# A change to a kernel

A Trainium2 kernel in raw Bass. Each change is traced through the code before it is run; then its result is given, and at the end why.

## The inputs

From the reference program:

~~~python
D_MODEL = 1024
BATCH = 1
SEQ = 256
DEPTH = 4
DEC_BATCH = 8
DEC_SEQ = 1
PAST_LEN = 256
PAGE_SIZE = 128
N_MIXERS = 3
N_RET_LAYERS = (DEPTH + 2) // 3
N_POOL_LAYERS = (DEPTH + 1) // 3
N_ATT_LAYERS = DEPTH // 3
RET_HEADS = 4
RET_DK = D_MODEL // RET_HEADS
RET_DV = 2 * D_MODEL // RET_HEADS
RET_CHUNK = 128
RET_IN = 2 * RET_HEADS * RET_DK + 2 * RET_HEADS * RET_DV
POOL_WINDOWS = (2, 4, 8, 16)
POOL_GROUPS = len(POOL_WINDOWS)
POOL_GW = D_MODEL // POOL_GROUPS
POOL_PREV = max(POOL_WINDOWS) - 1
ATT_GROUPS = ((128, 1), (512, 4), (2048, 16))
ATT_HEADS = 16
ATT_DH = D_MODEL // ATT_HEADS
ATT_IN = len(ATT_GROUPS) * 3 * ATT_HEADS * ATT_DH
FFN_HIDDEN = ((8 * D_MODEL + 3 * 256 - 1) // (3 * 256)) * 256
NORM_EPS = 1e-6
GN_EPS = 1e-5
NEG_INF = -1e30
kernel_name = 'hybrid_retention_pool_dilated_decoder_step'
_drawn_inputs = setup_inputs
def setup_inputs(seed: int = 0) -> dict:
    key = jax.random.key(seed)
    ks = jax.random.split(key, 16)
    d = D_MODEL
    def nrm(k, shape, scale=1.0):
        return jax.random.normal(k, shape, jnp.float32) * scale
    wb = [min(w, PAST_LEN) for (w, _) in ATT_GROUPS]
    return {
        'x_prompt': nrm(ks[0], (BATCH, SEQ, d)),
        'x_sample': nrm(ks[1], (DEC_BATCH, DEC_SEQ, d)),
        'state_ret': nrm(ks[2], (N_RET_LAYERS, DEC_BATCH, RET_HEADS, RET_DK, RET_DV)),
        'state_pool': nrm(ks[3], (N_POOL_LAYERS, DEC_BATCH, POOL_PREV, d)),
        'cache_kv_g0': nrm(ks[4], (N_ATT_LAYERS, DEC_BATCH, wb[0], 2, ATT_HEADS, ATT_DH)),
        'cache_kv_g1': nrm(ks[5], (N_ATT_LAYERS, DEC_BATCH, wb[1], 2, ATT_HEADS, ATT_DH)),
        'cache_kv_g2': nrm(ks[6], (N_ATT_LAYERS, DEC_BATCH, wb[2], 2, ATT_HEADS, ATT_DH)),
        'norm_gains': 1.0 + nrm(ks[7], (DEPTH, 4, d), 0.05),
        'w_in_ret': nrm(ks[8], (N_RET_LAYERS, d, RET_IN), d ** -0.5),
        'w_out_ret': nrm(ks[9], (N_RET_LAYERS, RET_HEADS * RET_DV, d), (RET_HEADS * RET_DV) ** -0.5),
        'w_grp_pool': nrm(ks[10], (N_POOL_LAYERS, POOL_GROUPS, POOL_GW, POOL_GW), POOL_GW ** -0.5),
        'scale_pool': 1.0 + nrm(ks[11], (N_POOL_LAYERS, d), 0.1),
        'w_in_attn': nrm(ks[12], (N_ATT_LAYERS, d, ATT_IN), d ** -0.5),
        'w_out_attn': nrm(ks[13], (N_ATT_LAYERS, d, d), d ** -0.5),
        'w_ffn_in': nrm(ks[14], (DEPTH, d, 2 * FFN_HIDDEN), d ** -0.5),
        'w_ffn_out': nrm(ks[15], (DEPTH, FFN_HIDDEN, d), FFN_HIDDEN ** -0.5),
    }
def setup_inputs(seed=0):
    import zlib
    import numpy as np
    out = dict(_drawn_inputs(seed))
    spreads = {}
    factors = {}
    for name, (base, spread) in spreads.items():
        noise = np.random.default_rng([zlib.crc32(name.encode()), seed]).standard_normal(out[name].shape)
        drawn = base * np.exp(spread * noise) if base else spread * noise
        out[name] = __import__('jax').numpy.asarray(drawn.astype(out[name].dtype))
    for name, factor in factors.items():
        out[name] = (out[name] * factor).astype(out[name].dtype)
    return out
~~~

## The kernel

This version passes the check below. Parts that the changes do not touch are left out, as marked.

~~~python
from contextlib import ExitStack
import numpy as np
import concourse.bass as bass
from concourse import mybir
F32 = mybir.dt.float32
F32R = mybir.dt.float32r
ALU = mybir.AluOpType
ACT = mybir.ActivationFunctionType
AX = mybir.AxisListType
P = 128
D = 1024
SEQ = 256
DECB = 8
T = SEQ + DECB
KD = D // P
DEPTH = 4
FFN = 2816
KF = FFN // P
# ... lines 19 to 25 left out
UC = 256
UMAX = 8 * UC
RAW = 3
SPL = 3
FO_K = ((0, 6), (6, 11), (11, 17), (17, 22))
N_SUB = 2 * DEPTH
# ... lines 32 to 82 left out
def trunk(nc, io):
    (x_prompt, x_sample, state_ret, state_pool, cache0, cache1, cache2, gains_d, w_in_ret, w_out_ret,
     w_grp, scale_pool, w_in_attn, w_out_attn, w_ffn_in, w_ffn_out, t_base, t_ret, t_pool, t_att,
     y_prompt, y_sample, ret_p, ret_s, pool_p, pool_s, kv0_p, kv0_s, kv1_p, kv1_s, kv2_p, kv2_s) = io
# ... lines 87 to 90 left out
    where = {}
    for sub in range(N_SUB):
# ... lines 93 to 126 left out
    NU = len(units)
    size = [int(np.prod(u.shape[1:])) for u in units]
    on_pool = []
    for sub in range(N_SUB):
        end = where[sub + 1, "in"] if sub + 1 < N_SUB else NU
        whole = sub % 2 == 0 and sub // 2 % 3 == 0
        after = sub % 2 == 1 and sub // 2 % 3 == 0
        on_pool += [u % 2 == 1 or (whole and n >= 2) or (after and n < 2)
                    for n, u in enumerate(range(where[sub, "in"], end))]
    lo_count = [sum(on_pool[v] == on_pool[u] for v in range(u + 1)) for u in range(NU)]
    pair_at = {}
    npair = 0
    for sub in range(N_SUB):
# ... lines 140 to 142 left out
        elif sub // 2 % 3 == 0:
            npair += 24
        elif sub // 2 % 3 == 2:
            npair += 36
        pair_at[sub, "out"] = npair
# ... lines 148 to 153 stand in the diff
    with ctx:
        def sb(name, shape, dt=F32, stack=ctx):
            return stack.enter_context(nc.sbuf_tensor(name, shape, dt))
        def sem(name):
            return ctx.enter_context(nc.semaphore(name))
        acc = ctx.enter_context(nc.psum_tensor("acc", [P, 4, 512], F32))
        mix = ctx.enter_context(nc.psum_tensor("mix", [P, 4, 512], F32))
        raw = sb("raw", [P, RAW, UMAX])
        w_hi = sb("w_hi", [P, SPL, UMAX], F32R)
        w_lo = sb("w_lo", [P, SPL, UMAX], F32R)
        xT = sb("xT", [P, KD, T])
        y = sb("y", [P, KD, T])
        sq = sb("sq", [P, KD, T])
        g_hi = sb("g_hi", [P, KD, T], F32R)
        g_lo = sb("g_lo", [P, KD, T], F32R)
        tbase = sb("tbase", [P, 2 * P + 2])
        gains = sb("gains", [P, KD, 17])
# ... lines 171 to 176 stand in the diff
            h_hi = sb("h_hi", [P, KF, T], F32R, s)
            h_lo = sb("h_lo", [P, KF, T], F32R, s)
# ... lines 179 to 182 left out
        with ExitStack() as s:
            ro_hi = sb("ro_hi", [P, 16, T], F32R, s)
            ro_lo = sb("ro_lo", [P, 16, T], F32R, s)
# ... lines 186 to 224 left out
            rows_out = sb("rows_out", [P, 2, D], F32, s)
            srows_out = sb("srows_out", [DECB, D], F32, s)
# ... lines 227 to 236 left out
        dP, dst = sq[0:32, 6, 0:UC], sq[0:32, 7, 2 * P:2 * P + 4]
# ... lines 238 to 246 left out
        def scores_in(i):
            wide_bank = mix[:, 2:4, :] if i <= 24 else acc[:, 2 * (i % 2):2 * (i % 2) + 2, :]
            return wide_bank.rearrange("p b n -> p (b n)")
        dbias = tatt[:, 9 * P:9 * P + 2 * AH].rearrange("p (x h) -> p x h", x=2)
# ... lines 251 to 257 stand in the diff
        ao_hi_ready, ao_lo_ready = sem("ao_hi_ready"), sem("ao_lo_ready")
        stat, std_ready, rstd_ready = sem("stat"), sem("std_ready"), sem("rstd_ready")
        x_new, g_hi_ready, g_lo_ready = sem("x_new"), sem("g_hi_ready"), sem("g_lo_ready")
        x_squared, pre_summed = sem("x_squared"), sem("pre_summed")
# ... lines 262 to 296 left out
        q_staged = sem("q_staged")
        qb_done, qb_read, ds_ready, ds_turned, dmax_ready, dp_exp, dp_ready, dpt_done, dpt_ready, dpv_done, \
# ... lines 299 to 305 stand in the diff
            def cache_part(quad, kv):
                buf, landed = ((kc, kc_in), (vc, vc_in))[kv]
                cols = slice(quad * UC, (quad + 1) * UC)
                v0 = cache0[0].rearrange("b w t h e -> w b t (h e)")[:, :, kv, cols]
                sp.dma_start(buf[:, :, 0, :], v0).then_inc(landed, 16)
                v1 = cache1[0].rearrange("b (w s) t h e -> w b s t (h e)", s=4)[:, :, 0, kv, cols]
                sp.dma_start(buf[0:64, :, 1, :], v1).then_inc(landed, 16)
                v2 = cache2[0].rearrange("b (w s) t h e -> w b s t (h e)", s=16)[:, :, 0, kv, cols]
                sp.dma_start(buf[64:80, :, 1, :], v2).then_inc(landed, 16)
            for u in range(NU):
                n = u - where[ATT_SUB, "in"]
                if n in (18, 27, 36):
                    sp.wait_ge(qb_read, 8 * (n // 9 - 1))
                    cache_part(n // 9 - 1, 0)
                if n in (22, 31, 40):
                    sp.wait_ge(dpv_read, 2 * ((n - 4) // 9 - 1))
                    cache_part((n - 4) // 9 - 1, 1)
                if u >= RAW:
                    v = u - RAW
                    sp.wait_ge(lo_by_pool if on_pool[v] else lo_by_dve, lo_count[v])
# ... lines 326 to 331 stand in the diff
            def hi(u):
                if u >= NU:
                    return
                act.wait_ge(raw_landed[u % RAW], 16 * (u // RAW + 1))
                if u >= SPL:
                    act.wait_ge(unit_done, u - SPL + 1)
# ... lines 338 to 365 stand in the diff
            sqf = sq[:, :, :].rearrange("p k t -> p (k t)")
            act.dma_start(sqf[0:DECB, 0:D], x_sample.rearrange("b s d -> (b s) d")).then_inc(in_x, 16)
            act.dma_start(sqf[0:16, D:2 * D], gains_d.rearrange("l g d -> (l g) d")).then_inc(in_x, 16)
            act.dma_start(sqf[16:17, D:2 * D], scale_pool).then_inc(in_x, 16)
            hi(0)
            hi(1)
            def ret_mixer(sub):
                r = ret_subs.index(sub)
                u0 = where[sub, "in"]
                if r:
                    act.wait_ge(unit_done, u0)
# ... lines 377 to 390 left out
                def sample_out(gh, par):
                    act.wait_ge(qs_done, 8 * (gh + 1))
                    A(oT[:, par, :, SEQ:T], mix[:, 0, 0:32].rearrange("p (v b) -> p v b", v=4), ACT.Copy,
                      scale=1.0 / 16).then_inc(os_ready, 1)
                def gn_square(gh):
                    act.wait_ge(gn_cent, gh + 1)
                    A(gsq[:], oT[:, gh % 2], ACT.Square).then_inc(gn_sq, 1)
                def gn_sqrt(gh):
                    act.wait_ge(gn_var, gh + 1)
                    A(gstd[:], mix[:, 0, 0:T], ACT.Sqrt, bias=eps_gn, scale=1.0 / RDV).then_inc(gn_std, 1)
                def ro_split(gh):
                    act.wait_ge(gn_out, gh + 1)
                    h = gh % RH
                    A(ro_hi[:, 4 * h:4 * h + 4, :], oT[:, gh % 2], ACT.Copy).then_inc(ro_hi_ready, 1)
                for h in range(RH):
                    gh, par = RH * r + h, h % 2
                    ub = u0 + 6 * h
                    pb = pair_at[sub, "in"] + 6 * h
                    for s in range(6):
                        if s >= 4:
                            act.wait_ge(acc_read, pb + s + 1)
                            g2 = gT[:, par, 2 * (s - 4):2 * (s - 4) + 2, :]
# ... lines 413 to 419 stand in the diff
                            act.wait_ge(tk_done, gh + 1)
                            A(k_row, mix[0:DECB, 2, 0:RDK], ACT.Copy).then_inc(krow_ready, 1)
                            if h == 0:
                                act.wait_ge(tab_ret, 16 * (r + 1))
                            A(kz[:], mix[:, 1, :].rearrange("p (c k) -> p c k", c=2), ACT.Copy,
                              scale=zeta[:, h:h + 1]).then_inc(kz_ready, 1)
                        if h and s == 3:
                            sample_out(gh - 1, 1 - par)
                        if s == 4:
# ... lines 429 to 436 left out
                            A(k_stack[32:40, :], k_row, ACT.Copy).then_inc(k_stack_hi, 1)
# ... lines 438 to 460 left out
                uo = where[sub, "out"]
# ... lines 462 to 477 left out
            def ffn(sub):
                lay = sub // 2
                u0, uo = where[sub, "in"], where[sub, "out"]
# ... lines 481 to 487 stand in the diff
                    act.wait_ge(hid_ready, n + 1)
                    A(h_hi[:, 2 * j:2 * j + 2, :], hid[:, j % 2], ACT.Copy).then_inc(h_hi_ready, 1)
                for p in range(4):
                    for j in range(4):
                        hi(uo + 4 * p + j + 2)
                    post_square(sub, p)
                post_std(sub)
            def pool_mixer(sub):
                u0 = where[sub, "out"]
# ... lines 497 to 516 left out
            def att_mixer(sub):
# ... lines 518 to 564 left out
                def scaled(i):
                    n = 3 * P * (i % 2 + 1)
                    act.wait_ge(rl_ready, i + 1)
                    A(sc[i % 2][:, 0:n], sc[i % 2][:, 0:n], ACT.Copy, scale=rl[:, i % 2:i % 2 + 1])\
                        .then_inc(p_ready, 1)
# ... lines 570 to 574 left out
                def decode(quad, s):
# ... lines 576 to 578 left out
                    if s <= 3:
# ... lines 580 to 583 left out
                        A(qsel[:].rearrange("p b (j r) -> p (b j) r", j=8),
                          tatt[:, at:at + 16].unsqueeze(2).broadcast_to([P, 16, 16]), ACT.Copy).then_inc(qsel_ready, 1)
# ... lines 586 to 599 left out
                def ao_hi(k):
# ... lines 601 to 607 stand in the diff
                        scaled(round_at(n - 1))
# ... lines 609 to 647 left out
            for sub in range(N_SUB):
# ... lines 649 to 651 left out
                elif sub == POOL_SUB:
                    pool_mixer(sub)
                elif sub == ATT_SUB:
# ... lines 655 to 671 stand in the diff
            steps = [0]
            def mark(ins):
                steps[0] += 1
                ins.then_inc(dve_step, 1)
                return steps[0]
            def link(ins):
                dve.wait_ge(dve_step, mark(ins))
            def wide(ap, n):
                return ap.unsqueeze(1).broadcast_to([ap.shape[0], n, ap.shape[-1]])
            def lo(u):
                if u >= NU or on_pool[u]:
                    return
                dve.wait_ge(hi_split, u + 1)
                TT(w_lo[:, u % SPL, 0:size[u]], raw[:, u % RAW, 0:size[u]],
# ... lines 686 to 741 stand in the diff
                def one_key(n):
# ... lines 743 to 827 left out
                uo = where[sub, "out"]
                for p in range(4):
                    post_evac(sub, p, uo + (2, 3, 5, 7)[p])
            def ffn(sub):
                lay = sub // 2
# ... lines 833 to 839 stand in the diff
                    dve.wait_ge(unit_done, u0 + 2 * j + 2)
                    if n:
                        dve.wait_ge(hid_ready, n)
                    TT(up[:], pair_bank(p0 + 2 * j + 1), wide(rstd_pre[:], 2), ALU.mult).then_inc(acc_read, 1)
                    dve.wait_ge(acc_read, p0 + 2 * j + 2)
# ... lines 845 to 847 left out
                    TT(hid[:, j % 2], up[:], silu_gate[:, j % 2], ALU.mult).then_inc(hid_ready, 1)
# ... lines 849 to 852 left out
            def pool_mixer(sub):
                u0 = where[sub, "out"]
# ... lines 855 to 883 left out
            def att_mixer(sub):
# ... lines 885 to 936 left out
                def decode_end(q, s):
                    if s == 5:
                        dve.wait_ge(dp_exp, q + 1)
                        link(nc.vector.reciprocal(dst[:, 2:3], dst[:, 1:2]))
                        TS(dP, dP, dst[:, 2:3], None, ALU.mult).then_inc(dp_ready, 1)
                    if s >= 7:
                        t = s - 7
                        dve.wait_ge(dpv_done, 2 * q + t + 1)
                        for half in range(2):
                            a = 64 * half
                            src = mix[a:a + 64, 3, 320 + 32 * t:352 + 32 * t].rearrange("p (b h) -> p b h", h=4)
                            ins = nc.vector.tensor_copy(y[a:a + 64, 2 * q + t, SEQ:T], src[:, :, 2 * t + half])
                        ins.then_inc(dpv_read, 1)
                def ao_lo(k):
                    dve.wait_ge(ao_hi_ready, k + 1)
                    TT(g_lo[:, k, :], y[:, k, :], g_hi[:, k, :].bitcast(F32), ALU.subtract).then_inc(ao_lo_ready, 1)
                for n in range(36):
                    quad, s = n // 9, n % 9
                    if quad:
# ... lines 956 to 962 stand in the diff
                    dve.wait_ge(unit_done, u0 + n + 1)
                    if kind == 0:
                        STT(aq[:, par, g], pair_bank(p0 + n), ADH ** -0.5, wide(rstd_pre[:], 2),
                            ALU.mult, ALU.mult).then_inc(acc_read, 1)
                    else:
                        TT(ak[:, par, g] if kind == 1 else av, pair_bank(p0 + n),
                           wide(rstd_pre[:], 2), ALU.mult).then_inc(acc_read, 1)
                    if s == 7:
                        dve.wait_ge(acc_read, p0 + n)
                        if quad:
                            dve.wait_ge(qr_turned, quad)
                        nc.vector.tensor_copy(qstage.rearrange("p t (g b) -> p g t b", g=3),
                                              aq[:, par, :, :, SEQ:T]).then_inc(q_staged, 1)
# ... lines 976 to 995 left out
                for p in range(4):
# ... lines 997 to 1003 stand in the diff
                    pool_mixer(sub)
                elif sub == ATT_SUB:
                    att_mixer(sub)
# ... lines 1007 to 1012 stand in the diff
            def lo(u):
                if u >= NU or not on_pool[u]:
                    return
                pool.wait_ge(hi_split, u + 1)
                TT(w_lo[:, u % SPL, 0:size[u]], raw[:, u % RAW, 0:size[u]],
                   w_hi[:, u % SPL, 0:size[u]].bitcast(F32), ALU.subtract).then_inc(lo_by_pool, 1)
            def ret_mixer(sub):
                r = ret_subs.index(sub)
                u0 = where[sub, "in"]
                if r:
                    pool.wait_ge(unit_done, u0)
# ... lines 1024 to 1078 left out
        def _(pe):
            MM, TR = nc.tensor.matmul, nc.tensor.transpose
            def proj(u, pair, x_hi, x_lo, ks, first=True, last=True, ready=None, at=0,
                     done=True, between=()):
                between = dict(enumerate(between))
                def part_over(j, k):
                    if k == len(ks) - 1 and ready is None and between.get(j):
                        between[j]()
                pe.wait_ge(hi_split, u + 1)
                if first and pair >= 2:
                    pe.wait_ge(acc_read, pair - 1)
                order = [(t, k) for t in range(2) for k in range(len(ks))]
                if ready is not None:
                    order = [(t, k) for k in range(len(ks)) for t in range(2)]
                for t, k in order:
                    if ready is not None and t == 0:
                        ready(ks[k])
                    o = (at + k) * UC + t * P
                    out, wh = acc[:, 2 * (pair % 2) + t, 0:T], w_hi[:, u % SPL, o:o + P]
                    MM(out, wh, x_hi[:, ks[k], :], start=first and k == 0, stop=False)
                    MM(out, wh, x_lo[:, ks[k], :], start=False, stop=False)
                    part_over(t, k)
                pe.wait_ge(lo_by_pool if on_pool[u] else lo_by_dve, lo_count[u])
                for t, k in order:
                    o = (at + k) * UC + t * P
                    ins = MM(acc[:, 2 * (pair % 2) + t, 0:T], w_lo[:, u % SPL, o:o + P], x_hi[:, ks[k], :],
                             start=False, stop=last and k == len(ks) - 1)
                    if t == 0:
# ... lines 1107 to 1116 stand in the diff
                        pe.wait_ge(*wait)
# ... lines 1118 to 1127 stand in the diff
            pe.wait_ge(in_tab, 16)
            pe.wait_ge(in_x, 64)
            for k in range(KD):
# ... lines 1131 to 1137 left out
            def ret_mixer(sub):
                r = ret_subs.index(sub)
                u0 = where[sub, "in"]
# ... lines 1141 to 1169 left out
                def gn_variance(gh):
                    pe.wait_ge(gn_cent, gh + 1)
                    column_sums([(gsq[:, 0, :], (gn_sum2, gh + 1)), (gsq[:, 1, :], None)], gn_var)
                for h in range(RH):
                    gh, par = RH * r + h, h % 2
                    ub, pb = u0 + 6 * h, pair_at[sub, "in"] + 6 * h
# ... lines 1176 to 1185 stand in the diff
                                pe.wait_ge(o_ready, 2 * gh)
                            for c in range(2):
                                for kt in range(2):
                                    ins = MM(mix[:, 1, c * P:(c + 1) * P], rk[:, kt, c * P:(c + 1) * P],
# ... lines 1190 to 1217 left out
                        if s == 5:
# ... lines 1219 to 1244 left out
                            pe.sem_inc(s1_done, 1)
                uo, po = where[sub, "out"], pair_at[sub, "out"]
                first_half, pieces = list(range(8)), (list(range(8, 12)), list(range(12, 16)))
                pe.wait_ge(ro_lo_ready, RH * r + 2)
                for p in range(2):
                    n = 24 + 4 * p
                    proj(uo + p, po + p, ro_hi, ro_lo, first_half, last=False,
                         between=(lambda: sample(n), lambda: sample(n + 1), lambda: sample(n + 2)))
# ... lines 1253 to 1257 left out
                proj(uo + 3, po + 1, ro_hi, ro_lo, pieces[0], first=False, last=False, done=False)
                gn_variance(RH * r + 3)
                pe.wait_ge(ro_lo_ready, RH * r + 4)
                for p in range(2):
# ... lines 1262 to 1282 stand in the diff
                n = DECB * PREV
                for k in range(KD):
                    ins = TR(mix[:, 1 + k // 4, (k % 4) * n:(k % 4 + 1) * n], prev[:, k * P:(k + 1) * P],
                             ident[0:n, 0:n])
# ... lines 1287 to 1289 left out
                for bank in range(4):
                    for k in range(4):
                        a, b = (SEQ - PREV, SEQ) if bank < 2 else (SEQ, T)
                        ins = TR(mix[0:b - a, bank, k * P:(k + 1) * P], xn[:, 4 * (bank % 2) + k, a:b], ident)
# ... lines 1294 to 1300 stand in the diff
                turned, scored = [0], [0]
                def banks_free():
# ... lines 1303 to 1317 left out
                def turn_rows(m):
                    quad, g, kind = m // 9, m % 9 // 3, m % 3
                    src = ak[:, quad % 2, g] if kind == 1 else av
# ... lines 1321 to 1405 left out
                    pe.wait_ge(ao_lo_ready, k + 1)
# ... lines 1407 to 1415 stand in the diff
                        decode_read(quad - 1, s)
# ... lines 1417 to 1435 left out
                proj(uo, po, g_hi, g_lo, [0, 1, 2, 3], last=False, ready=ao_wait, done=False)
# ... lines 1437 to 1444 stand in the diff
                elif sub == POOL_SUB:
                    pool_mixer(sub)
                elif sub == ATT_SUB:
                    att_mixer(sub)
# ... lines 1449 to 1463 stand in the diff
_OUTS = [(1, SEQ, D), (DECB, 1, D), (2, 1, RH, RDK, RDV), (2, DECB, RH, RDK, RDV), (1, 1, PREV, D),
# ... lines 1465 to 1481 left out
~~~

## The check

Each version is built for the chip and then run in the instruction-level simulator with its race detector on. The run must end, and the outputs must be finite and agree with the reference within bounds. A version can fail by a data race, a semaphore race, a deadlock, NaN or inf, wrong values, a read of memory that it has not written, or a refusal by the build. The simulator fills memory that was never written with NaN and refuses most reads of bytes that still belong to an earlier tile. The race detector takes semaphore waits and drains, with what follows from them, as order. Queue order serves between TensorE's matmuls and transposes, except in the row-tile case below; on another engine it does not order a compute instruction's write after an earlier compute instruction's read, whatever the distance. It also counts as data races, when nothing orders them, two engines on one PSUM bank and 32-partition quadrant, reads included; two matmuls from different row tiles of one tiling mode into one bank and quadrant; and two Pool instructions in which different Q7 cores both read or both write the same 16 partitions, the cores being counted from each operand's start partition. A wait on an engine's compute instruction covers its earlier compute instructions. Most reads of SBUF or PSUM bytes last written under another tensor's name are refused, padding included.

## Change 1, to the kernel above

~~~diff
--- before.py
+++ after.py
@@ -148,6 +148,10 @@
         npair += 4
     ret_subs = [s for s in range(0, N_SUB, 2) if s // 2 % 3 == 0]
     POOL_SUB, ATT_SUB = 2, 4
+    def out_end(sub):
+        return where[sub + 1, "in"] if sub + 1 < N_SUB else NU
+    def x_at(sub, k):
+        return 5 * sub + (1, 2, 3, 3, 4, 4, 5, 5)[k]
     def gbase(sub):
         return KD * (sub - (1 if sub > POOL_SUB else 0))
     ctx = ExitStack()
@@ -171,6 +175,7 @@
         std = sb("std", [P, T])
         rstd_post = sb("rstd_post", [P, T])
         rstd_pre = sb("rstd_pre", [P, T])
+        warm = sb("warm", [P, 1])
         ident, ones = tbase[:, 0:P], tbase[:, P:2 * P]
         eps_rms, eps_gn = tbase[:, 2 * P:2 * P + 1], tbase[:, 2 * P + 1:2 * P + 2]
         with ExitStack() as s:
@@ -251,7 +256,7 @@
         in_x, in_tab = sem("in_x"), sem("in_tab")
         raw_landed = [sem(f"raw_landed{i}") for i in range(RAW)]
         hi_split, lo_by_dve, lo_by_pool = sem("hi_split"), sem("lo_by_dve"), sem("lo_by_pool")
-        unit_done, acc_read = sem("unit_done"), sem("acc_read")
+        unit_done, half_done, acc_read = sem("unit_done"), sem("half_done"), sem("acc_read")
         init_turned, init_read = sem("init_turned"), sem("init_read")
         dve_step = sem("dve_step")
         y_squared, y_gained, post_summed = sem("y_squared"), sem("y_gained"), sem("post_summed")
@@ -299,7 +304,8 @@
             dpv_read = (sem("qb_done"), sem("qb_read"), sem("ds_ready"), sem("ds_turned"), sem("dmax_ready"),
                         sem("dp_exp"), sem("dp_ready"), sem("dpt_done"), sem("dpt_ready"), sem("dpv_done"),
                         sem("dpv_read"))
-        fin_turned, fin_ready, stored = sem("fin_turned"), sem("fin_ready"), sem("stored")
+        fin_turned, fin_by_act, fin_by_dve, stored = (
+            sem("fin_turned"), sem("fin_by_act"), sem("fin_by_dve"), sem("stored"))
         block = ctx.enter_context(nc.Block())
         @block.sync
         def _(sp):
@@ -326,6 +332,14 @@
                 k = units[u].shape[1]
                 sp.dma_start(raw[:, u % RAW, 0:k * UC].rearrange("p (k n) -> p k n", k=k), units[u])\
                     .then_inc(raw_landed[u % RAW], 16)
+            for half in range(2):
+                cols = slice(512 * half, 512 * half + 512)
+                sp.wait_ge(fin_by_act, 2 * half + 2)
+                sp.dma_start(y_sample.rearrange("b s d -> (b s) d")[:, cols], srows_out[:, cols]).then_inc(stored, 16)
+                sp.wait_ge(fin_by_dve, half + 1)
+                sp.dma_start(y_prompt[0].rearrange("(c p) d -> p c d", p=P)[:, :, cols], rows_out[:, :, cols])\
+                    .then_inc(stored, 16)
+            sp.wait_ge(stored, 64)
         @block.scalar
         def _(act):
             A = nc.scalar.activation
@@ -338,28 +352,46 @@
                 A(w_hi[:, u % SPL, 0:size[u]], raw[:, u % RAW, 0:size[u]], ACT.Copy).then_inc(hi_split, 1)
             def pre_norm(sub):
                 kind = 0 if sub % 2 == 0 else 2
+                for j in range(4):
+                    if sub != POOL_SUB:
+                        for k in (2 * j, 2 * j + 1):
+                            act.wait_ge(x_new, x_at(sub, k))
+                            A(g_hi[:, k, :], xT[:, k, :], ACT.Copy,
+                              scale=gains[:, k, 4 * (sub // 2) + kind:4 * (sub // 2) + kind + 1])\
+                                .then_inc(g_hi_ready, 1)
+                    act.wait_ge(x_new, x_at(sub, 2 * j + 1))
+                    A(sq[:, 2 * j:2 * j + 2, :], xT[:, 2 * j:2 * j + 2, :], ACT.Square).then_inc(x_squared, 1)
                 if sub != POOL_SUB:
-                    for k in range(KD):
-                        act.wait_ge(x_new, 4 * sub + k // 2 + 1)
-                        A(g_hi[:, k, :], xT[:, k, :], ACT.Copy,
-                          scale=gains[:, k, 4 * (sub // 2) + kind:4 * (sub // 2) + kind + 1])\
-                            .then_inc(g_hi_ready, 1)
-                act.wait_ge(x_new, 4 * sub + 4)
-                A(sq[:], xT[:], ACT.Square).then_inc(x_squared, 1)
+                    hi(where[sub, "in"] + 2)
                 act.wait_ge(stat, 2 * sub + 1)
                 A(std[:], mix[:, 0, 0:T], ACT.Sqrt, bias=eps_rms, scale=1.0 / D).then_inc(std_ready, 1)
-            def post_square(sub, p):
-                act.wait_ge(acc_read, pair_at[sub, "out"] + p + 1)
-                A(sq[:, 2 * p:2 * p + 2, :], y[:, 2 * p:2 * p + 2, :], ACT.Square).then_inc(y_squared, 1)
-                act.wait_ge(y_squared, 4 * sub + p + 1)
+            def post_gain(sub, p):
+                kind = 1 if sub % 2 == 0 else 3
                 for k in (2 * p, 2 * p + 1):
-                    kind = 1 if sub % 2 == 0 else 3
                     ins = A(y[:, k, :], y[:, k, :], ACT.Copy,
                             scale=gains[:, k, 4 * (sub // 2) + kind:4 * (sub // 2) + kind + 1])
                 ins.then_inc(y_gained, 1)
+            def post_square(sub, p):
+                pair = pair_at[sub, "out"] + p
+                if p < 3:
+                    act.wait_ge(acc_read, pair + 1)
+                    A(sq[:, 2 * p:2 * p + 2, :], y[:, 2 * p:2 * p + 2, :], ACT.Square).then_inc(y_squared, 1)
+                    act.wait_ge(y_squared, 5 * sub + p + 1)
+                    post_gain(sub, p)
+                else:
+                    A(warm[:], eps_rms, ACT.Sqrt)
+                    for t in range(2):
+                        if t == 0:
+                            act.wait_ge(half_done, sub + 1)
+                        else:
+                            act.wait_ge(unit_done, out_end(sub))
+                        A(sq[:, 6 + t, :], acc[:, 2 * (pair % 2) + t, 0:T], ACT.Square,
+                          scale=gains[:, 6 + t, 16:17] if sub == POOL_SUB else 1.0).then_inc(y_squared, 1)
             def post_std(sub):
                 act.wait_ge(stat, 2 * sub + 2)
                 A(std[:], mix[:, 0, 0:T], ACT.Sqrt, bias=eps_rms, scale=1.0 / D).then_inc(std_ready, 1)
+                act.wait_ge(acc_read, pair_at[sub, "out"] + 4)
+                post_gain(sub, 3)
             act.dma_start(tbase[:], t_base).then_inc(in_tab, 16)
             act.dma_start(y[:, :, :].rearrange("p k t -> p (k t)")[:, 0:2 * D].rearrange("p (c d) -> p c d", c=2),
                           x_prompt[0].rearrange("(c p) d -> p c d", p=P)).then_inc(in_x, 16)
@@ -413,7 +445,8 @@
                             A(g2, g2, ACT.Silu).then_inc(g_silu, 1)
                         if h and s < 4:
                             st_move(8 * (h - 1) + 2 * s)
-                        hi(ub + s + 2)
+                        if h or s:
+                            hi(ub + s + 2)
                         if h and s < 4:
                             st_move(8 * (h - 1) + 2 * s + 1)
                         if s == 3:
@@ -481,7 +514,8 @@
                 p0 = pair_at[sub, "in"]
                 for j in range(KF // 2):
                     n = (KF // 2) * lay + j
-                    hi(u0 + 2 * j + 2)
+                    if j:
+                        hi(u0 + 2 * j + 2)
                     act.wait_ge(acc_read, p0 + 2 * j + 1)
                     A(silu_gate[:, j % 2], gate[:, j % 2], ACT.Silu).then_inc(silu_done, 1)
                     hi(u0 + 2 * j + 3)
@@ -601,7 +635,8 @@
                     A(g_hi[:, k, :], y[:, k, :], ACT.Copy).then_inc(ao_hi_ready, 1)
                 for n in range(36):
                     quad, s = n // 9, n % 9
-                    hi(u0 + n + 2)
+                    if n:
+                        hi(u0 + n + 2)
                     if quad:
                         decode(quad - 1, s)
                     if round_at(n - 1) is not None:
@@ -655,17 +690,12 @@
                     att_mixer(sub)
                 else:
                     ret_mixer(sub)
-            for j in range(6):
-                act.wait_ge(fin_turned, j + 1)
-                half = slice((j % 2) * 512, (j % 2) * 512 + 512)
-                if j < 4:
-                    A(rows_out[:, j // 2, half], mix[:, j, :], ACT.Copy).then_inc(fin_ready, 1)
-                else:
-                    A(srows_out[:, half], acc[0:DECB, j - 4, :], ACT.Copy).then_inc(fin_ready, 1)
-            act.wait_ge(fin_ready, 6)
-            act.dma_start(y_prompt[0].rearrange("(c p) d -> p c d", p=P), rows_out[:]).then_inc(stored, 16)
-            act.dma_start(y_sample.rearrange("b s d -> (b s) d"), srows_out[:]).then_inc(stored, 16)
-            act.wait_ge(stored, 32)
+            for half in range(2):
+                cols = slice(512 * half, 512 * half + 512)
+                act.wait_ge(fin_turned, 3 * half + 1)
+                A(rows_out[:, 0, cols], mix[:, half, :], ACT.Copy).then_inc(fin_by_act, 1)
+                act.wait_ge(fin_turned, 3 * half + 3)
+                A(srows_out[:, cols], acc[0:DECB, half, :], ACT.Copy).then_inc(fin_by_act, 1)
         @block.vector
         def _(dve):
             TT, TS, STT = nc.vector.tensor_tensor, nc.vector.tensor_scalar, nc.vector.scalar_tensor_tensor
@@ -686,56 +716,91 @@
                    w_hi[:, u % SPL, 0:size[u]].bitcast(F32), ALU.subtract).then_inc(lo_by_dve, 1)
             def pair_bank(pair):
                 return acc[:, 2 * (pair % 2):2 * (pair % 2) + 2, 0:T]
-            def rest(sub):
+            def g_rest(sub, k):
+                if sub == N_SUB or sub == POOL_SUB:
+                    return
                 kind = 0 if sub % 2 == 0 else 2
+                dve.wait_ge(g_hi_ready, gbase(sub) + k + 1)
+                STT(g_lo[:, k, :], xT[:, k, :],
+                    gains[:, k, 4 * (sub // 2) + kind:4 * (sub // 2) + kind + 1],
+                    g_hi[:, k, :].bitcast(F32), ALU.mult, ALU.subtract).then_inc(g_lo_ready, 1)
+            def pre_sum(sub):
+                dve.wait_ge(x_squared, 4 * sub + 2)
+                link(TT(sq[:, 0:2, :], sq[:, 0:2, :], sq[:, 2:4, :], ALU.add))
+            def pre_rest(sub):
+                dve.wait_ge(x_squared, 4 * sub + 3)
+                TT(sq[:, 0:2, :], sq[:, 0:2, :], sq[:, 4:6, :], ALU.add).then_inc(pre_summed, 1)
                 if sub != POOL_SUB:
-                    for k in range(KD):
-                        dve.wait_ge(g_hi_ready, gbase(sub) + k + 1)
-                        STT(g_lo[:, k, :], xT[:, k, :],
-                            gains[:, k, 4 * (sub // 2) + kind:4 * (sub // 2) + kind + 1],
-                            g_hi[:, k, :].bitcast(F32), ALU.mult, ALU.subtract).then_inc(g_lo_ready, 1)
-                dve.wait_ge(x_squared, sub + 1)
-                link(TT(sq[:, 0:4, :], sq[:, 0:4, :], sq[:, 4:8, :], ALU.add))
-                TT(sq[:, 0:2, :], sq[:, 0:2, :], sq[:, 2:4, :], ALU.add).then_inc(pre_summed, 1)
+                    lo(where[sub, "in"] + 2)
                 dve.wait_ge(std_ready, 2 * sub + 1)
                 link(nc.vector.reciprocal(rstd_pre[:], std[:]))
             def post_evac(sub, p, u):
                 if p == 3:
-                    dve.wait_ge(y_squared, 4 * sub + 3)
+                    dve.wait_ge(y_squared, 5 * sub + 3)
                     TT(sq[:, 0:2, :], sq[:, 0:2, :], sq[:, 4:6, :], ALU.add).then_inc(post_summed, 1)
                 pair = pair_at[sub, "out"] + p
-                dve.wait_ge(unit_done, u + 1)
-                if sub == POOL_SUB:
-                    TS(y[:, 2 * p, :], acc[:, 2 * (pair % 2), 0:T], gains[:, 2 * p, 16:17], None, ALU.mult)
-                    TS(y[:, 2 * p + 1, :], acc[:, 2 * (pair % 2) + 1, 0:T], gains[:, 2 * p + 1, 16:17], None,
-                       ALU.mult).then_inc(acc_read, 1)
+                if p == 3:
+                    dve.wait_ge(half_done, sub + 1)
+                else:
+                    dve.wait_ge(unit_done, u + 1)
+                if p == 3 or sub == POOL_SUB:
+                    for t in range(2):
+                        if p == 3 and t == 1:
+                            dve.wait_ge(unit_done, u + 1)
+                        dst, src = y[:, 2 * p + t, :], acc[:, 2 * (pair % 2) + t, 0:T]
+                        if sub == POOL_SUB:
+                            ins = TS(dst, src, gains[:, 2 * p + t, 16:17], None, ALU.mult)
+                        else:
+                            ins = nc.vector.tensor_copy(dst, src)
+                    ins.then_inc(acc_read, 1)
                 else:
                     nc.vector.tensor_copy(y[:, 2 * p:2 * p + 2, :], pair_bank(pair)).then_inc(acc_read, 1)
-                if p == 1 or p == 2:
-                    dve.wait_ge(y_squared, 4 * sub + 2)
                 if p == 2:
+                    dve.wait_ge(y_squared, 5 * sub + 2)
                     link(TT(sq[:, 0:2, :], sq[:, 0:2, :], sq[:, 2:4, :], ALU.add))
             def post_update(sub):
                 dve.wait_ge(std_ready, 2 * sub + 2)
                 link(nc.vector.reciprocal(rstd_post[:], std[:]))
-                scaled = {}
-                for p in range(5):
-                    if p < 4:
-                        yp = y[:, 2 * p:2 * p + 2, :]
-                        dve.wait_ge(y_gained, 4 * sub + p + 1)
-                        scaled[p] = mark(TT(yp, yp, wide(rstd_post[:], 2), ALU.mult))
-                    if p:
-                        q = slice(2 * p - 2, 2 * p)
-                        dve.wait_ge(dve_step, scaled[p - 1])
-                        TT(xT[:, q, :], xT[:, q, :], y[:, q, :], ALU.add).then_inc(x_new, 1)
-                dve.wait_ge(x_new, 4 * (sub + 2))
+                nxt = sub + 1
+                done = {}
+                def scaled(a, b):
+                    dve.wait_ge(y_gained, 4 * sub + a // 2 + 1)
+                    done[a] = mark(TT(y[:, a:b, :], y[:, a:b, :], wide(rstd_post[:], b - a), ALU.mult))
+                def added(a, b):
+                    dve.wait_ge(dve_step, done[a])
+                    TT(xT[:, a:b, :], xT[:, a:b, :], y[:, a:b, :], ALU.add).then_inc(x_new, 1)
+                scaled(0, 1)
+                added(0, 1)
+                scaled(1, 2)
+                g_rest(nxt, 0)
+                added(1, 2)
+                scaled(2, 4)
+                g_rest(nxt, 1)
+                added(2, 4)
+                scaled(4, 6)
+                g_rest(nxt, 2)
+                g_rest(nxt, 3)
+                added(4, 6)
+                scaled(6, 8)
+                g_rest(nxt, 4)
+                g_rest(nxt, 5)
+                added(6, 8)
+                if nxt < N_SUB:
+                    pre_sum(nxt)
+                    g_rest(nxt, 6)
+                    g_rest(nxt, 7)
+                    pre_rest(nxt)
             for k in range(KD):
                 dve.wait_ge(init_turned, k + 1)
                 nc.vector.tensor_copy(gains[:, k, :], mix[:, k % 4, T:T + 17])
                 nc.vector.tensor_copy(xT[:, k, :], mix[:, k % 4, 0:T]).then_inc(init_read, 1)
             dve.wait_ge(init_read, KD)
-            dve.sem_inc(x_new, 4)
+            dve.sem_inc(x_new, 5)
             lo(0)
+            for k in range(KD):
+                g_rest(0, k)
+            pre_sum(0)
+            pre_rest(0)
             def ret_mixer(sub):
                 r = ret_subs.index(sub)
                 u0 = where[sub, "in"]
@@ -833,7 +898,8 @@
                 u0, uo, p0 = where[sub, "in"], where[sub, "out"], pair_at[sub, "in"]
                 for j in range(KF // 2):
                     n = (KF // 2) * lay + j
-                    lo(u0 + 2 * j + 2)
+                    if j:
+                        lo(u0 + 2 * j + 2)
                     dve.wait_ge(unit_done, u0 + 2 * j + 1)
                     TT(gate[:, j % 2], pair_bank(p0 + 2 * j), wide(rstd_pre[:], 2), ALU.mult).then_inc(acc_read, 1)
                     lo(u0 + 2 * j + 3)
@@ -956,7 +1022,8 @@
                         decode(quad - 1, s)
                     if round_at(n - 1) is not None:
                         inverse(round_at(n - 1))
-                    lo(u0 + n + 2)
+                    if n:
+                        lo(u0 + n + 2)
                     if quad:
                         decode_end(quad - 1, s)
                     par, g, kind = quad % 2, s // 3, s % 3
@@ -997,7 +1064,6 @@
                     lo(uo + p + 2)
                     post_evac(sub, p, uo + p)
             for sub in range(N_SUB):
-                rest(sub)
                 if sub % 2:
                     ffn(sub)
                 elif sub == POOL_SUB:
@@ -1007,6 +1073,10 @@
                 else:
                     ret_mixer(sub)
                 post_update(sub)
+            for half in range(2):
+                dve.wait_ge(fin_turned, 3 * half + 2)
+                nc.vector.tensor_copy(rows_out[:, 1, 512 * half:512 * half + 512], mix[:, 2 + half, :])\
+                    .then_inc(fin_by_dve, 1)
         @block.gpsimd
         def _(pool):
             TT = nc.gpsimd.tensor_tensor
@@ -1107,10 +1177,45 @@
                         part_over(2, k)
                 if done:
                     ins.then_inc(unit_done, 1)
-            def g_ready(sub):
-                def wait(k):
+            def proj_two(sub):
+                u, pair = where[sub, "in"], pair_at[sub, "in"]
+                pe.wait_ge(hi_split, u + 2)
+                if pair:
+                    pe.wait_ge(acc_read, pair)
+                for k in range(KD):
+                    if k == 6:
+                        pre_stat(sub)
                     pe.wait_ge(g_lo_ready, gbase(sub) + k + 1)
-                return wait
+                    for i in range(2):
+                        for t in range(2):
+                            out, wh = acc[:, 2 * ((pair + i) % 2) + t, 0:T], w_hi[:, (u + i) % SPL, k * UC + t * P:
+                                                                                  k * UC + t * P + P]
+                            MM(out, wh, g_hi[:, k, :], start=(k == 0), stop=False)
+                            MM(out, wh, g_lo[:, k, :], start=False, stop=False)
+                    for i in range(2):
+                        if k == 0:
+                            pe.wait_ge(lo_by_pool if on_pool[u + i] else lo_by_dve, lo_count[u + i])
+                        for t in range(2):
+                            ins = MM(acc[:, 2 * ((pair + i) % 2) + t, 0:T],
+                                     w_lo[:, (u + i) % SPL, k * UC + t * P:k * UC + t * P + P], g_hi[:, k, :],
+                                     start=False, stop=(k == KD - 1))
+                        if k == KD - 1:
+                            ins.then_inc(unit_done, 1)
+            def proj_last(u, pair, x_hi, x_lo, ks, first):
+                pe.wait_ge(hi_split, u + 1)
+                pe.wait_ge(lo_by_pool if on_pool[u] else lo_by_dve, lo_count[u])
+                if first:
+                    pe.wait_ge(acc_read, pair - 1)
+                for t in range(2):
+                    out = acc[:, 2 * (pair % 2) + t, 0:T]
+                    for k in range(len(ks)):
+                        wh = w_hi[:, u % SPL, k * UC + t * P:k * UC + t * P + P]
+                        MM(out, wh, x_hi[:, ks[k], :], start=first and k == 0, stop=False)
+                        MM(out, wh, x_lo[:, ks[k], :], start=False, stop=False)
+                    for k in range(len(ks)):
+                        ins = MM(out, w_lo[:, u % SPL, k * UC + t * P:k * UC + t * P + P], x_hi[:, ks[k], :],
+                                 start=False, stop=(k == len(ks) - 1))
+                    ins.then_inc(unit_done if t else half_done, 1)
             def column_sums(parts, signal):
                 for j, (src, wait) in enumerate(parts):
                     if wait:
@@ -1118,10 +1223,11 @@
                     ins = MM(mix[:, 0, 0:T], ones, src, start=(j == 0), stop=(j == len(parts) - 1))
                 ins.then_inc(signal, 1)
             def pre_stat(sub):
-                column_sums([(sq[:, 0, :], (pre_summed, sub + 1)), (sq[:, 1, :], None)], stat)
+                column_sums([(sq[:, 0, :], (pre_summed, sub + 1)), (sq[:, 1, :], None),
+                             (sq[:, 6, :], (x_squared, 4 * sub + 4)), (sq[:, 7, :], None)], stat)
             def post_stat(sub):
                 column_sums([(sq[:, 0, :], (post_summed, sub + 1)), (sq[:, 1, :], None),
-                             (sq[:, 6, :], (y_squared, 4 * sub + 4)), (sq[:, 7, :], None)], stat)
+                             (sq[:, 6, :], (y_squared, 5 * sub + 4)), (sq[:, 7, :], (y_squared, 5 * sub + 5))], stat)
             KK = list(range(KD))
             yf = y[:, :, :].rearrange("p k t -> p (k t)")
             sqf = sq[:, :, :].rearrange("p k t -> p (k t)")
@@ -1176,10 +1282,10 @@
                     for s in range(6):
                         n = 8 * (h - 1) + 2 * s
                         samples = (lambda: sample(n), None, lambda: sample(n + 1)) if h and s < 4 else ()
-                        proj(ub + s, pb + s, g_hi, g_lo, KK,
-                             ready=g_ready(sub) if h == 0 and s == 0 else None, between=samples)
                         if h == 0 and s == 0:
-                            pre_stat(sub)
+                            proj_two(sub)
+                        elif h or s > 1:
+                            proj(ub + s, pb + s, g_hi, g_lo, KK, between=samples)
                         if s == 2:
                             pe.wait_ge(acc_read, pb + 2)
                             if gh:
@@ -1262,21 +1368,25 @@
                     proj(uo + 2 + p, po + p, ro_hi, ro_lo, pieces[1], first=False, at=4)
                 for p in (2, 3):
                     for j in range(2):
-                        proj(uo + 2 * p + j, po + p, ro_hi, ro_lo, list(range(8 * j, 8 * j + 8)),
-                             first=(j == 0), last=(j == 1))
+                        if (p, j) == (3, 1):
+                            proj_last(uo + 7, po + 3, ro_hi, ro_lo, list(range(8, 16)), first=False)
+                        else:
+                            proj(uo + 2 * p + j, po + p, ro_hi, ro_lo, list(range(8 * j, 8 * j + 8)),
+                                 first=(j == 0), last=(j == 1))
             def ffn(sub):
                 lay = sub // 2
                 u0, uo = where[sub, "in"], where[sub, "out"]
                 p0, po = pair_at[sub, "in"], pair_at[sub, "out"]
-                proj(u0, p0, g_hi, g_lo, KK, ready=g_ready(sub))
-                pre_stat(sub)
-                proj(u0 + 1, p0 + 1, g_hi, g_lo, KK)
+                proj_two(sub)
                 for j in range(2, KF):
                     proj(u0 + j, p0 + j, g_hi, g_lo, KK)
                 for p in range(4):
                     for j, (a, b) in enumerate(FO_K):
                         pe.wait_ge(h_lo_ready, (KF // 2) * lay + (b + 1) // 2)
-                        proj(uo + 4 * p + j, po + p, h_hi, h_lo, list(range(a, b)), first=(j == 0), last=(j == 3))
+                        if (p, j) == (3, 3):
+                            proj_last(uo + 15, po + 3, h_hi, h_lo, list(range(a, b)), first=False)
+                        else:
+                            proj(uo + 4 * p + j, po + p, h_hi, h_lo, list(range(a, b)), first=(j == 0), last=(j == 3))
             def pool_mixer(sub):
                 pre_stat(sub)
                 pe.wait_ge(prev_in, 16)
@@ -1294,7 +1404,10 @@
                     ins.then_inc(xn_turned, 1)
                 for g in range(4):
                     pe.wait_ge(z_lo_ready, g + 1)
-                    proj(where[sub, "out"] + g, pair_at[sub, "out"] + g, g_hi, g_lo, [2 * g, 2 * g + 1])
+                    if g < 3:
+                        proj(where[sub, "out"] + g, pair_at[sub, "out"] + g, g_hi, g_lo, [2 * g, 2 * g + 1])
+                    else:
+                        proj_last(where[sub, "out"] + g, pair_at[sub, "out"] + g, g_hi, g_lo, [6, 7], first=True)
             def att_mixer(sub):
                 u0, p0 = where[sub, "in"], pair_at[sub, "in"]
                 uo, po = where[sub, "out"], pair_at[sub, "out"]
@@ -1407,9 +1520,8 @@
                 for n in range(36):
                     quad, s = n // 9, n % 9
                     if n == 0:
-                        proj(u0, p0, g_hi, g_lo, KK, ready=g_ready(sub))
-                        pre_stat(sub)
-                    else:
+                        proj_two(sub)
+                    elif n > 1:
                         proj(u0 + n, p0 + n, g_hi, g_lo, KK,
                              between=(lambda: decode(quad - 1, s),) if quad else ())
                     if quad:
@@ -1437,8 +1549,9 @@
                 values(31)
                 proj(uo, po, g_hi, g_lo, [4, 5], first=False, last=False, ready=ao_wait, at=4, done=False)
                 proj(uo, po, g_hi, g_lo, [6, 7], first=False, ready=ao_wait, at=6)
-                for p in range(1, 4):
+                for p in (1, 2):
                     proj(uo + p, po + p, g_hi, g_lo, KK)
+                proj_last(uo + 3, po + 3, g_hi, g_lo, KK, first=True)
             for sub in range(N_SUB):
                 if sub % 2:
                     ffn(sub)
@@ -1449,15 +1562,16 @@
                 else:
                     ret_mixer(sub)
                 post_stat(sub)
-            pe.wait_ge(x_new, 4 * (N_SUB + 1))
-            for j in range(6):
-                for k in range(4):
-                    kk = 4 * (j % 2) + k
-                    if j < 4:
-                        ins = TR(mix[:, j, k * P:(k + 1) * P], xT[:, kk, (j // 2) * P:(j // 2 + 1) * P], ident)
-                    else:
-                        ins = TR(acc[0:DECB, j - 4, k * P:(k + 1) * P], xT[:, kk, SEQ:T], ident)
-                ins.then_inc(fin_turned, 1)
+            for half in range(2):
+                pe.wait_ge(x_new, x_at(N_SUB, 4 * half + 3))
+                for c in range(3):
+                    for k in range(4):
+                        kk = 4 * half + k
+                        if c < 2:
+                            ins = TR(mix[:, 2 * c + half, k * P:(k + 1) * P], xT[:, kk, c * P:(c + 1) * P], ident)
+                        else:
+                            ins = TR(acc[0:DECB, half, k * P:(k + 1) * P], xT[:, kk, SEQ:T], ident)
+                    ins.then_inc(fin_turned, 1)
 _INS = ["x_prompt", "x_sample", "state_ret", "state_pool", "cache_kv_g0", "cache_kv_g1", "cache_kv_g2",
         "norm_gains", "w_in_ret", "w_out_ret", "w_grp_pool", "scale_pool", "w_in_attn", "w_out_attn",
         "w_ffn_in", "w_ffn_out"]
~~~

### Trace

1. Hunks in order.
- `out_end` and `x_at` are new index helpers.
- `warm` [P,1] adds 4 bytes per partition.
- Semaphore `half_done` is new; `fin_ready` becomes `fin_by_act` and `fin_by_dve`.
- SP gains the output stores from `rows_out` and `srows_out`.
- ACT: `pre_norm` squares in four parts and calls `hi(u0+2)`. `post_square` at p == 3 reads `acc` directly. `post_std` applies the last gain. `hi` is skipped at the first trip of the ret, ffn and att loops, and the final copies are split.
- DVE: `rest` becomes `g_rest`, `pre_sum` and `pre_rest`. `post_evac` at p == 3 copies per bank. `post_update` is interleaved, `x_new` starts at 5, `lo` skips its first trip, and there are final copies from `mix` banks 2 and 3.
- PE: `proj_two` does units u0 and u0+1 together. `proj_last` signals `half_done`, then `unit_done`. The column sums take four parts, and the final transposes go by half.

2. `x_new` counts. The start is `dve.sem_inc(x_new, 5)`. Each `post_update` calls `added` five times: (0,1), (1,2), (2,4), (4,6), (6,8). For sub 1, k = 0, `x_at` gives 6, the first add of sub 0; k = 2, 3 give 8, the third add. For sub 4, k = 7 the value is 25 = 5 + 4·5. The end waits are `x_at(8,3)` = 43 and `x_at(8,7)` = 45, with total 5 + 40 = 45. All are reachable and name the right add.

3. Squares. `x_squared` rises 4 per sub, `y_squared` 5 per sub (p = 0, 1, 2 once, p = 3 twice). `pre_sum` waits 4·sub+2 and folds sq[2:4] into sq[0:2]; `pre_rest` waits 4·sub+3 and folds sq[4:6]. PE adds 0, 1, 6, 7 and waits 4·sub+4. That sums all eight. For the post sums, p == 2 waits 5·sub+2, p == 3 waits 5·sub+3, and PE waits 5·sub+4 and 5·sub+5. The arithmetic agrees.

4. Does the interleaved `post_update` deadlock? `g_rest(nxt, 0)` waits for `g_hi_ready`, which ACT gives in `pre_norm(nxt)` once `x_at(nxt,0)` is met; `added(0,1)` came before it. ACT reaches `pre_norm` only after `post_gain(sub, 3)`, which needs `acc_read` at `pair_at+4`; DVE gave that in `post_evac` p == 3, before `post_update`. `g_rest(nxt, 5)` needs the add of (4,6), already issued. `g_rest(nxt, 6)` comes after `added(6,8)`. `pre_sum` needs two squares, which need adds up to (2,4). No cycle appears.

5. `proj_two` on sub 0: `hi_split` ≥ 2 is met by `hi(0)`, `hi(1)`; `lo(0)` is DVE's and `lo(1)` Pool's. For k = 0..5 PE waits g_lo counts 1..6. At k = 6 it does `pre_stat(0)`, which needs `pre_summed` 1; DVE issues that after all eight `g_rest`, without waiting on PE. The later `lo(u0+2)` in `pre_rest`, where that unit is DVE's, waits `hi_split` u0+3, which ACT issues before its wait on `stat`. ACT's `hi(u0+2)` waits `unit_done` u0, every earlier unit, so it does not depend on `proj_two`. For later subs, `acc_read` ≥ pair frees both bank pairs of `acc`. In ret, s = 1 is skipped since `proj_two` did it; in ffn the loop starts at 2; in att n = 1 is skipped. Each unit gets one `unit_done`.

6. `start` flags in `proj_two`: each of the four outputs lies in its own bank, with `start` on its k = 0 matmul alone. The `mix` bank 0 matmuls at k = 6 touch another bank, so no open sum is cleared.

7. `proj_last`: the t = 0 group finishes and raises `half_done`; then t = 1 goes to the next bank and raises `unit_done`. On ret, ffn and att, `first` matches what precedes; with `first=False` the t = 0 matmuls continue the open groups. One `half_done` per sub, so sub+1 is the right count. While t = 1 is written, readers of bank t = 0 are in a different bank, which is allowed.

8. Who reads the last pair? ACT at p == 3:
`act.wait_ge(half_done, sub + 1)`, then `A(sq[:, 6 + t, :], acc[:, 2 * (pair % 2) + t, 0:T], ACT.Square, ...)`.
DVE at p == 3: `dve.wait_ge(half_done, sub + 1)`, then `dst, src = y[:, 2 * p + t, :], acc[:, 2 * (pair % 2) + t, 0:T]` and a copy or TS. Both read the same bank, all 128 partitions, for t = 0, and again for t = 1 after `unit_done`. Is either ordered behind the other?
For sub 0, pair = `pair_at[0,"out"]` + 3 = 24 + 3 = 27 by the printed `npair += 24`, if nothing precedes it; pair % 2 = 1, so banks 2 and 3. ACT's waits before the reads are `half_done` 1 and `unit_done`, both PE's. Its earlier `acc_read` wait covers p = 2 only. DVE waits `y_squared` 3, which covers ACT's squares of p = 0..2, not the fourth and fifth increments. DVE's `acc_read` for p = 3 comes after its own copies, and ACT waits on it only in `post_std`, after its squares.

9. Could another wait close it? The waits directly before the reads are on PE's signals alone; one producer waking two engines orders neither against the other. ACT's `warm` Sqrt is no ordering. The t = 1 reads are likewise unordered: ACT waits `unit_done` at `out_end(sub)`, DVE at u+1, the same unit. Before the change ACT squared `y` in SBUF after `acc_read`, so the overlap is new. The Trainium skill's PSUM page says that ScalarE and VectorE reading one bank and quadrant together raises a collision, reads included, and the check counts that as a data race. This one stays open.

10. Remaining places. ACT's gain on y[6:8] waits for `acc_read` and DVE's scaling waits for `y_gained`. The p == 3 squares write sq[6:8], while DVE's TT uses sq[0:2] and sq[4:6]: disjoint. `warm` reads `eps_rms` from the table, loaded at start. PE's next use of those `acc` banks follows `post_stat`, which waits `y_squared` 5·sub+5, so ACT's read is covered against PE.

11. Final part. `fin_turned` reaches 6: half 0 gives 1 (c = 0, bank 0), 2 (c = 1, bank 2), 3 (acc bank 0). ACT waits 1 and 3, DVE waits 2; half 1 the same plus 3, in banks 1, 3 and acc 1. SP waits `fin_by_act` 2, 4 and `fin_by_dve` 1, 2. Four stores give 64. Here the two engines use separate banks.

12. Weighing: counts and progress hold as far as printed. The fault is in `post_square` and `post_evac` at p == 3, present on every schedule since no wait separates the reads, and met first at the end of sub 0. The forecast is a PSUM bank conflict between ACT's Square and DVE's copy, reported as a data race.

Verdict before the run: it fails with a data race (chance of passing: 4 in 100).

### Result

The version failed with a data race.

~~~text
PsumBankConflict: PSUM bank conflict (core 0): Activation READ(acc) and the earlier DVE READ(acc) both use PSUM bank 2, partitions 0-31, and nothing orders them: the earlier instruction is DVE instruction #174 and engine Activation is only synchronized with DVE instructions through #171.
Prior Instruction I-3342 : DVE TensorCopy wait:S[half_done]>=1 out=[dt.float32@y_set+1584:[[2112, 128], [1, 264]]] in=[dt.float32@acc_set+1024:[[2048, 128], [1, 264]]] 
Current Instruction I-979 : ACT Activation wait:S[half_done]>=1 out=[dt.float32@sq_set+1584:[[2112, 128], [1, 264]]] in=[dt.float32@acc_set+1024:[[2048, 128], [1, 264]], 0, 1, 0] func=ActivationFunctionType.Square  update:S[y_squared]++1
~~~

## Trying a fix

Step 8 found it: I-979, the Square in post_square, and I-3342, the DVE copy in post_evac at p == 3, both read acc bank 2 behind half_done 1 alone. DVE needs a wait on each bank's y_squared; the t = 1 bank has the same gap.

~~~diff
--- before.py
+++ after.py
@@ -746,4 +746,6 @@
                 if p == 3 or sub == POOL_SUB:
                     for t in range(2):
+                        if p == 3:
+                            dve.wait_ge(y_squared, 5 * sub + 4 + t)
                         if p == 3 and t == 1:
                             dve.wait_ge(unit_done, u + 1)
~~~

Each copy or TS of the last pair now follows ACT's Square of that bank, while the Square of t = 1 may meet only the copy of t = 0, in another bank. Counts 5 * sub + 4 and 5 * sub + 5 are ACT's own increments, and ACT waits for acc_read + 4 only after both, so no cycle arises. The main risk is a later fault in the rearranged norms or left-out mixer lines that this first stop hid. Chance of passing: 80 in 100.

The patched version passed the check.

The run confirms that both banks' reads are now ordered and that the hidden fault feared in the forecast did not appear in the simulator; the version was not run on a chip. The patch cures the fault. It gives up the overlap of ACT's Square with DVE's copy of the same bank, and keeps the direct read of `acc`. The kept DVE waits on `half_done` and `unit_done` are now implied. No other place needed mending for the check; hunks were not tested singly.

## Why change 1 failed

The deciding rule is stated by the check and the Trainium skill's PSUM page: two engines on one bank and quadrant need order, reads included. Before the change, ACT's `acc_read` wait in `post_square` stood for every p, and ACT squared DVE's copy in `y`, so DVE was the last pair's one reader in `acc`. The change kept that wait for p < 3 alone.

A chip would be harmed when the reads overlap: the page measured collision errors and wrong data even for ScalarE and VectorE reads. This kernel was not run on one.

The trace in hindsight. The forecast before the first run was right. Step 8 decided it, by setting the two p == 3 readers side by side and computing the pair and its banks; step 9 ruled out the remaining waits. The trace named no second fault beyond the t = 1 half of the same one, which the patched version orders as well. The `x_new` counts, `proj_two`, `proj_last`, the interleaved update and the final stores of steps 2 to 7 and 11 stand unchanged in the patched version. Its pass agrees with those steps, though it tests the hunks together and none alone.

To carry over. When a reader is moved from an SBUF copy to the PSUM bank itself, list every other engine that reads or writes that bank in the same 32-partition quadrants, and find waits that order the two accesses, directly or through another engine. Either may go first when both only read. A shared wait on the TensorE producer orders neither against the other.
